# A change to a kernel

A Trainium2 kernel in raw Bass. Each change is traced through the code before it is run; then its result is given, and at the end why.

## The inputs

From the reference program:

~~~python
D_MODEL = 1024
BATCH = 1
SEQ = 256
DEPTH = 2
CHUNK = 64
EPS = 1e-6
ROPE_BASE = 10000.0
RET_HEADS = 4
RET_DIM = 128
RET_VDIM = 128
ATT_HEADS = 8
ATT_DIM = 64
ATT_LEFT_CHUNKS = 8
REL_CLIP = 128
REL_SIZE = CHUNK - 1 + REL_CLIP + 1
SB_HEADS = 16
SB_DIM = 64
SB_BLOCK = 128
N_EXPERTS = 16
N_GROUPS = 4
TOP_K = 2
D_EXPERT = 512
N_EVEN = (DEPTH + 1) // 2
N_ODD = DEPTH // 2
RET_W = RET_HEADS * RET_DIM
RET_VW = RET_HEADS * RET_VDIM
ATT_W = ATT_HEADS * ATT_DIM
EVEN_IN = 2 * RET_W + 2 * RET_VW + 3 * ATT_W
EVEN_MIX = RET_VW + ATT_W
EVEN_SPLITS = (RET_W, 2 * RET_W, 2 * RET_W + RET_VW, 2 * RET_W + 2 * RET_VW,
               2 * RET_W + 2 * RET_VW + ATT_W, 2 * RET_W + 2 * RET_VW + 2 * ATT_W)
SB_W = SB_HEADS * SB_DIM
ODD_IN = 3 * SB_W
HEAD_DIM = 64
N_A_LAYERS = DEPTH // 2
N_B_LAYERS = DEPTH - N_A_LAYERS
MEM_LEN = 256
MEM_HEADS = 4
MEM_W = MEM_HEADS * HEAD_DIM
RWKV_HEADS = (D_MODEL - MEM_W) // HEAD_DIM
RWKV_W = RWKV_HEADS * HEAD_DIM
BLOCK = 128
def setup_inputs(seed=0):
    out = dict(first_inputs(seed))
    for name, value in second_inputs(seed + 1).items():
        if name != "x":
            out[name + "_2"] = value
    return out
def setup_inputs(seed=0):
    import zlib
    import numpy as np
    out = dict(_drawn_inputs(seed))
    spreads = {}
    factors = {'att_q_norm_g': 8.0,
     'att_k_norm_g': 3.64,
     'ffn_pre_norm_2': 4.765,
     'mix_norm_2': 3.517,
     'ffn_post_norm_2': 5.769,
     'mem_norm_2': 8.0,
     'mem_q_norm_2': 8.0,
     'mem_k_norm_2': 8.0,
     'a_w_up_2': 5.368,
     'a_a0_2': 3.176,
     'a_kk_scale_2': 64.0,
     'a_k_a_2': 6.016,
     'a_lnx_g_2': 52.633,
     'a_lnx_b_2': 64.0,
     'b_q_norm_2': 8.0,
     'kv_norm_2': 22.355,
     'kv_k_norm_2': 21.697,
     'rel_bias_2': 17.36}
    for name, (base, spread) in spreads.items():
        noise = np.random.default_rng([zlib.crc32(name.encode()), seed]).standard_normal(out[name].shape)
        drawn = base * np.exp(spread * noise) if base else spread * noise
        out[name] = __import__('jax').numpy.asarray(drawn.astype(out[name].dtype))
    for name, factor in factors.items():
        out[name] = (out[name] * factor).astype(out[name].dtype)
    return out
~~~

## The kernel

This version passes the check below. Parts that the changes do not touch are left out, as marked.

~~~python
from contextlib import ExitStack
import math
import numpy as np
import concourse.bass as bass
from concourse import mybir
F32 = mybir.dt.float32
F32R = mybir.dt.float32r
BF16 = mybir.dt.bfloat16
U32 = mybir.dt.uint32
ALU = mybir.AluOpType
ACT = mybir.ActivationFunctionType
AX = mybir.AxisListType
P = 128
T = 256
NT = T // P
D = 1024
KD = D // P
# ... lines 18 to 21 left out
PIECE = 2048
CHUNK = 64
EVEN_W = 3584
# ... lines 25 to 32 left out
ADA_W = 6 * D
ADA_HALF = ADA_W // 2
ADA_PIECES = KD * ADA_W // PIECE
ADA_PER_ROW = ADA_W // PIECE
# ... lines 37 to 42 left out
    same = (i[:, None] // CHUNK) == (i[None, :] // CHUNK)
    jj, tt = i[:, None], i[None, :]
# ... lines 45 to 83 left out
class Plan:
    def __init__(self):
        self.pieces = []
# ... lines 87 to 92 stand in the diff
        self.gemm_chunks = self.gemm_pieces = self.swi_chunks = self.split = 0
    def add(self, kind, what, free):
        s = self.slot
        self.loads[s] += 1
        self.pieces.append(dict(kind=kind, what=what, slot=s, after=[self.held[s]], landed=16 * self.loads[s]))
        self.held[s] = free
        self.slot = (s + 1) % RAW
    def rwkv(self):
# ... lines 101 to 113 stand in the diff
        self.swi[name] = dict(base=self.swi_chunks, n=n, first=len(self.pieces), no=len(self.swi), split=self.split)
# ... lines 115 to 118 left out
        for kind, c in order:
            self.split += 1
            self.add(kind, (name, c), ("w_lo", self.split))
# ... lines 122 to 130 stand in the diff
    p.gemm("odd_out", D)
# ... lines 132 to 145 left out
PL = plan()
SWIGLUS = list(PL.swi)
HT, XN, PROJ, ROWS, WORK = 0, 2048, 4096, 11264, 15360
# ... lines 149 to 151 left out
JOB_BASE = {"att": 0, "mem0": 16, "mem1": 24, "dil": 32}
def build(nc, a, out):
    ctx = ExitStack()
    with ctx:
        def sb(name, shape, dt=F32):
            return ctx.enter_context(nc.sbuf_tensor(name, shape, dt))
        sems = {}
        def sem(name):
            if name not in sems:
                sems[name] = ctx.enter_context(nc.semaphore(name))
            return sems[name]
# ... lines 163 to 176 left out
        mcols = sb("mcols", [P, 2, 4, KD])
        mgain = sb("mgain", [P, 4, KD])
        cact = sb("cact", [P, KD])
        tiny = sb("tiny", [P, 162])
# ... lines 181 to 184 left out
        psum = ctx.enter_context(nc.psum_tensor("psum", [P, 8, 512], F32))
        def bank(b, n=1):
            return psum[:, b, :] if n == 1 else psum[:, b:b + n, :].rearrange("p b n -> p (b n)")
        def view(off, *dims):
            n = int(np.prod(dims))
            v = pool[:, off:off + n]
            if len(dims) == 2:
                return v.rearrange("p (a b) -> p a b", a=dims[0])
            if len(dims) == 3:
                return v.rearrange("p (a b c) -> p a b c", a=dims[0], b=dims[1])
            return v
        off = 0
        K = {}
        for nm, w in (("ident", 128), ("ones", 128), ("neg_from", 128), ("neg_ones", 128), ("chunk_incl", 128),
                      ("head_ones", 128), ("head_cols", 2), ("lower", 16)):
            K[nm] = keep[:, off:off + w]
            off += w
        ident = K["ident"]
# ... lines 203 to 208 stand in the diff
            return ring[:, s * PIECE:(s + 1) * PIECE]
        rwkv_par = ring[:, 0:2 * PIECE]
        def bc(ap, shape):
            return ap.to_broadcast(shape)
        csilu = cact
# ... lines 214 to 270 left out
        F = view(PROJ, SHIFT_TILES, T)
        sh_tmp = [view(PROJ + 5632 + 260 * i, 260) for i in range(4)]
        W = [view(WORK + 1536 * i, 6, T) for i in range(6)]
        Wf = [view(WORK + 1536 * i, 1536) for i in range(6)]
        Fr, Fk, Fv = F[:, 0:6, :], F[:, 6:12, :], F[:, 12:18, :]
        rw_reset = view(XN, T)
        v_tok, b_tok, k_tok = (view(WORK + 1536 * i, NT, 768) for i in range(3))
# ... lines 278 to 292 stand in the diff
        v_d = view(PROJ + 1536, NT, 768)
# ... lines 294 to 299 left out
        def job(kind, h, t):
            half = slice(64 * (h % 2), 64 * (h % 2) + 64)
# ... lines 302 to 322 left out
        JOBS = {"att": [("att", h, t) for h in range(8) for t in range(NT)],
# ... lines 324 to 364 left out
        def moved(name, c):
            return EVAC[PL.gemms[name]["base"] + c]
# ... lines 367 to 414 left out
                sp.wait_ge(sem("ada_used"), ADA_PIECES + before)
# ... lines 416 to 460 left out
        def _(pl):
            pl.dma_start(cact[:, :], a["c"].rearrange("a (p t) -> p (a t)", t=KD)).then_inc(sem("c_in"), 16)
            pl.dma_start(x[:, :, :], a["x"].rearrange("a (t p) d -> p (a t) d", p=P)).then_inc(sem("x_in"), 16)
            pl.dma_start(keep[:, :], a["c_keep"]).then_inc(sem("keep_in"), 16)
            pl.dma_start(gcols[:, :, :], a["gain_cols"].rearrange("p (n k) -> p n k", k=KD)).then_inc(sem("cols_in"), 16)
            pl.dma_start(rcols[:, :], a["rwkv_cols"]).then_inc(sem("cols_in"), 16)
            pl.dma_start(gains64[:, :, :], a["gains64"].partition_broadcast(P).rearrange("p (n d) -> p n d", d=64))\
# ... lines 468 to 477 stand in the diff
            pl.dma_start(hot[0:12, 3, :], a["c_ban"]).then_inc(sem("hot_in"), 16)
            pl.dma_start(view(WORK + 4224, 2, 8), a["rel_t"].rearrange("(k p) n -> p k n", p=P)).then_inc(sem("hot_in"), 16)
            pl.dma_start(view(WORK + 4240, 12)[0:32, :], a["rel_bias_2"]).then_inc(sem("hot_in"), 16)
            pl.dma_start(view(WORK, 2176), a["c_even"]).then_inc(sem("even_in"), 16)
# ... lines 482 to 485 left out
            def toeplitz(dst, row, t):
                n = P * (t + 1)
# ... lines 488 to 493 stand in the diff
            pl.dma_start(anti, a["c_anti"]).then_inc(sem("anti_in"), 16)
            pl.wait_ge(sem("bias_in"), 256)
            pl.wait_ge(sem("even_in"), 16)
            for h in range(8):
                for t in range(NT):
                    b_ = bias_att(h, t)
                    pl.tensor_tensor(b_, b_, att_ban[:, 0:P] if t == 0 else att_ban[:, P:384], ALU.add)\
# ... lines 501 to 507 stand in the diff
            pl.wait_ge(sem("norm_T"), 4 * (NORMS.index("n_mix0") + 1))
# ... lines 509 to 520 left out
        def flat(v):
            return v if len(v.shape) == 2 else v.rearrange("p a b -> p (a b)")
# ... lines 523 to 547 left out
        for nm, bl in TRS.items():
            TR_BASE[nm] = n
            n += len(bl)
        def tr_counts(nm):
            e = TR_BASE[nm] + len(TRS[nm])
            return (e + 1) // 2, e // 2
        @block.tensor
        def _(pe):
            def landed(n):
                pe.wait_ge(sem(f"landed{PL.pieces[n]['slot']}"), PL.pieces[n]["landed"])
# ... lines 558 to 564 left out
                        pe.wait_ge(sem("tr_act" if e % 2 == 0 else "tr_dve"), e // 2 + 1)
# ... lines 566 to 571 left out
                    pe.wait_ge(sem("tr_act"), na)
# ... lines 573 to 586 left out
            def gemm(nm):
                g = PL.gemms[nm]
                for c in range(g["n"]):
                    G = g["base"] + c
                    kind = gemm_dst(nm, c)[0]
                    if G >= 4:
                        for e in EVAC[G - 4]:
                            pe.wait_ge(sem(e[0]), e[1])
# ... lines 595 to 601 stand in the diff
                        if kind in ("feat", "shift"):
                            for f in range(2):
                                dst = bank(pair + lo // 256)[:, T * f:T * f + T]
                                for k in range(ks):
                                    m = pe.matmul(dst, wt[:, k, P * f:P * f + P], hT[:, k, :], start=k == 0, stop=k == ks - 1)
                        else:
                            for t in range(NT):
                                for k in range(ks):
                                    m = pe.matmul(bank(pair + t)[:, lo:lo + cols], hT[:, k, P * t:P * t + P], wt[:, k, :],
                                                  start=k == 0, stop=k == ks - 1)
                        m.then_inc(sem("gemm_done"), 1)
# ... lines 613 to 664 left out
            def attention(kind, *ready):
# ... lines 666 to 668 left out
                for j in range(len(jobs) + 2):
# ... lines 670 to 690 left out
                    if 0 <= j - 1 < len(jobs):
# ... lines 692 to 696 left out
                        for sg_i, sg in enumerate(job(*jobs[j - 1])[0]):
                            for kt in range(len(sg["v"])):
                                o = T * sg_i + P * kt
                                m = pe.transpose(bank(4, 2)[:, P * k:P * k + P],
# ... lines 701 to 718 stand in the diff
            for k in range(2):
                m = pe.matmul(bank(6)[0:8, :], view(WORK + 4224, 2, 8)[:, k, :], hot[:, k, :], start=k == 0, stop=k == 1)
# ... lines 721 to 732 stand in the diff
# ... lines 733 to 757 left out
            def router(layer):
# ... lines 759 to 774 left out
                pe.wait_ge(sem("comb_act"), 4 * (layer + 1))
                pe.wait_ge(sem("comb_dve"), 4 * (layer + 1))
            norm("n_moe0")
            router(0)
# ... lines 779 to 785 stand in the diff
                pe.wait_ge(sem(e[0]), e[1])
            for s_ in range(18):
                if s_ < 16:
                    h = s_
                    half = slice(64 * (h % 2), 64 * (h % 2) + 64)
# ... lines 791 to 876 left out
            transposes("rw_v", ("rw_scaled", 1))
# ... lines 878 to 913 stand in the diff
                pe.wait_ge(sem("rw_state"), c + 1)
                if c > 0:
                    pe.wait_ge(sem("rw_y"), c)
# ... lines 917 to 924 left out
                pe.wait_ge(sem("rw_z"), c + 1)
# ... lines 926 to 930 left out
                rows = slice(q0, q0 + 64)
                for i in range(6):
                    cols = slice(P * i, P * i + P)
                    o = bank(6, 2)[:, cols]
# ... lines 935 to 963 stand in the diff
# ... lines 964 to 985 left out
        def _(act):
            done = [0]
            def step(ins):
                done[0] += 1
                ins.then_inc(sem("act_step"), 1)
                act.wait_ge(sem("act_step"), done[0])
# ... lines 992 to 1014 left out
            def gemm(nm):
                g = PL.gemms[nm]
                for c in range(g["n"]):
                    G = g["base"] + c
                    kind, dst = gemm_dst(nm, c)
                    if kind.startswith("resid"):
                        continue
                    act.wait_ge(sem("gemm_done"), PL.done_at[G])
                    ps = bank(2 * (G % 4))
                    if kind == "copy":
                        d = dst[:, 0, :]
                        act.activation(d, ps[:, 0:d.shape[1]], ACT.Copy).then_inc(sem("ev_act"), 1)
                    elif kind == "feat":
                        act.activation(flat(dst[:, 0:2, :]), ps, ACT.Copy,
                                       scale=0.125 if c < 2 else 1.0).then_inc(sem("ev_act"), 1)
                    elif kind == "kv":
                        for lo, hi, d, o in KV_PARTS[c]:
                            m = act.activation(d[:, 0, o:o + hi - lo], ps[:, lo:hi], ACT.Copy)
                        m.then_inc(sem("ev_act"), 1)
                    else:
                        for f in range(4):
                            n = 4 * c + f
                            if n > 3:
                                act.wait_ge(sem("shift_mixed"), n - 3)
                            tmp = sh_tmp[n % 4]
                            act.activation(tmp[:, 1:T + 1], bank(2 * (G % 4) + f // 2)[:, T * (f % 2):T * (f % 2) + T],
                                           ACT.Copy, scale=rcols[:, n:n + 1]).then_inc(sem("shift_mu"), 1)
# ... lines 1042 to 1046 left out
                        act.activation(dst, bank(4 + B % 4)[:, 0:P * len(srcs)], ACT.Copy).then_inc(sem("tr_act"), 1)
# ... lines 1048 to 1053 left out
                act.wait_ge(sem(f"landed{pc['slot']}"), pc["landed"] + 64 * turn)
                if not isinstance(n, int) or s["split"] + n > 2:
                    act.wait_ge(sem("w_used"), s["split"] + n - 2)
                act.activation(w_hi[:, r % 3, :], piece(s["first"] + r), ACT.Copy).then_inc(sem("w_split_hi"), 1)
# ... lines 1058 to 1089 left out
            def attention(kind):
                jobs, base = JOBS[kind], JOB_BASE[kind]
                for j in range(len(jobs) + 1):
                    J = base + j
                    if j < len(jobs):
# ... lines 1095 to 1099 left out
                        src = bank(2 * (j % 2), 2).rearrange("p (s n) -> p s n", n=T)[:, 0:len(segs), 0:n]
# ... lines 1101 to 1114 left out
            act.activation(csilu[:, :], cact[:, :], ACT.Silu).then_inc(sem("silu_done"), 1)
            def modulation(layer):
# ... lines 1117 to 1128 stand in the diff
                act.activation(xn[:, :, P * h:P * h + P], bank(2 + h % 2)[:, 0:T].rearrange("p (t n) -> p t n", t=NT),
                               ACT.Copy).then_inc(sem("ret_moved"), 1)
# ... lines 1131 to 1207 left out
            act.wait_ge(sem("rw_decayed"), 2)
# ... lines 1209 to 1223 stand in the diff
                act.activation(y_r[rows, t, :], bank(2, 2)[rows, 0:768], ACT.Copy).then_inc(sem("rw_y"), 1)
# ... lines 1225 to 1255 left out
        def _(dve):
            done = [0]
            def step(ins):
                done[0] += 1
                ins.then_inc(sem("dve_step"), 1)
                dve.wait_ge(sem("dve_step"), done[0])
# ... lines 1262 to 1279 left out
            def gemm(nm):
                g = PL.gemms[nm]
# ... lines 1282 to 1287 stand in the diff
                    if kind == "copy":
# ... lines 1289 to 1374 left out
                dve.tensor_tensor(w_lo[:, r % 3, :], piece(s["first"] + r), w_hi[:, r % 3, :].bitcast(F32),
                                  ALU.subtract).then_inc(sem("w_lo"), 1)
# ... lines 1377 to 1382 left out
            def swiglu(nm):
# ... lines 1384 to 1388 left out
                def product(c, q, n, e):
# ... lines 1390 to 1398 left out
                    dve.tensor_copy(flat(hid_hi[:, q % 2]), flat(h)).then_inc(sem("hid_round"), 1)
# ... lines 1400 to 1402 left out
                def ada_part(i, q):
                    dve.wait_ge(sem("ada1_landed"), 32 * i + 16 * q + 16)
                    half = acc[:, q * ADA_HALF:(q + 1) * ADA_HALF]
# ... lines 1406 to 1412 stand in the diff
                split_piece(nm, 4, 4)
# ... lines 1414 to 1435 left out
                for t in range(NT):
                    ps = bank(2 * t, 2)
                    if moe:
                        step(dve.tensor_tensor(xn[:, t, :], ps, grow[int(nm[-1])][1], ALU.mult))
                        m = dve.tensor_tensor(x[:, t, :], x[:, t, :], xn[:, t, :], ALU.add)
                    else:
# ... lines 1442 to 1454 stand in the diff
            dve.tensor_tensor(view(WORK + 4768, 512)[0:12, :], bank(7)[0:12, :], view(WORK + 2176, 4, 512)[0:12, 3, :],
                              ALU.add).then_inc(sem("bias_rows"), 1)
# ... lines 1457 to 1475 stand in the diff
            dve.wait_ge(sem("bias_out"), 32)
            for t in range(NT):
# ... lines 1478 to 1486 left out
                step(dve.tensor_tensor(r[3], x2, co, ALU.mult))
# ... lines 1488 to 1493 stand in the diff
                if h > 1:
# ... lines 1495 to 1511 left out
            def router(layer):
# ... lines 1513 to 1547 left out
                for b in range(1, 8, 2):
                    dve.wait_ge(sem("comb_ps"), 8 * layer + b + 1)
                    dve.tensor_copy(flat(comb_b[:, 2 * b:2 * b + 2, :]), bank(b)).then_inc(sem("comb_dve"), 1)
            split_piece("moe0", 0, 0)
            norm("n_moe0")
            split_h("moe0")
# ... lines 1554 to 1560 stand in the diff
            step(dve.memset(sb_zero, 0.0))
# ... lines 1562 to 1666 left out
            levels = par[:, 3072:3712].rearrange("p (l n) -> p l n", l=5)
# ... lines 1668 to 1704 stand in the diff
                t, q0 = c // 2, 64 * (c % 2)
                rows = slice(q0, q0 + 64)
                dve.wait_ge(sem("rw_z_ps"), c + 1)
                dve.wait_ge(sem("rw_u"), 6)
                dve.tensor_tensor(Z, bank(0, 2)[:, 0:768], U[:, t, :], ALU.add).then_inc(sem("rw_z"), 1)
# ... lines 1710 to 1720 left out
                for e in range(2):
                    hf = slice(64 * e, 64 * e + 64)
# ... lines 1723 to 1744 stand in the diff
            for t in range(NT):
                m = dve.tensor_reduce(hss[:, 12 * t:12 * t + 12], ys[t], AX.X, ALU.add)
# ... lines 1747 to 1845 left out
~~~

## The check

Each version is built for the chip and then run in the instruction-level simulator with its race detector on. The run must end, and the outputs must be finite and agree with the reference within bounds. A version can fail by a data race, a semaphore race, a deadlock, NaN or inf, wrong values, a read of memory that it has not written, or a refusal by the build. The simulator fills memory that was never written with NaN and refuses most reads of bytes that still belong to an earlier tile.

## Change 1, to the kernel above

~~~diff
--- before.py
+++ after.py
@@ -87,6 +87,7 @@
         self.held = [None] * RAW
         self.loads = [0] * RAW
         self.slot = 0
+        self.ada_order = []
         self.gemms = {}
         self.done_at = []
         self.swi = {}
@@ -101,13 +102,22 @@
         self.pieces.append(dict(kind="rwkv", what=0, slot=0, after=[self.held[0], self.held[1]], landed=0))
         self.held[0] = self.held[1] = ("rwkv_over", 1)
         self.slot = 2
-    def gemm(self, name, width, cols=256):
-        g = dict(base=self.gemm_chunks, n=-(-width // 512), width=width, first=len(self.pieces), cols=cols)
+    def ada(self, row, third):
+        self.ada_order.append((len(self.pieces), row, third))
+        self.add("ada", ADA_PER_ROW * row + third, ("ada_used", len(self.ada_order)))
+    def gemm(self, name, width, cols=256, between=()):
+        g = dict(base=self.gemm_chunks, n=-(-width // 512), width=width, pieces=[], cols=cols)
+        between = list(between)
         for o in range(0, width, cols):
             self.gemm_pieces += 1
+            g["pieces"].append(len(self.pieces))
             self.add("gemm", (name, o), ("gemm_done", self.gemm_pieces))
+            if between:
+                self.ada(*between.pop(0))
             if (o + cols) % 512 == 0 or o + cols >= width:
                 self.done_at.append(self.gemm_pieces)
+        for part in between:
+            self.ada(*part)
         self.gemm_chunks += g["n"]
         self.gemms[name] = g
     def swiglu(self, name, n):
@@ -122,9 +132,9 @@
         self.swi_chunks += n
 def plan():
     p = Plan()
-    for b in range(ADA_PIECES):
-        p.add("ada", b, ("ada_used", b + 1))
-    p.gemm("even_in", EVEN_W)
+    for row in range(KD):
+        p.ada(row, 0)
+    p.gemm("even_in", EVEN_W, between=[(row, third) for row in range(KD) for third in (1, 2)])
     p.gemm("even_out", D)
     p.swiglu("moe0", MOE_CHUNKS)
     p.gemm("odd_in", ODD_W)
@@ -203,6 +213,7 @@
         hT = view(HT, KD, T)
         xn = view(XN, NT, D)
         acc = view(PROJ, ADA_W)
+        acc_0 = [view(PROJ, PIECE), view(ROWS, PIECE), view(ROWS + PIECE, PIECE)]
         grow = [[view(ROWS + 2048 * l + 1024 * j, D) for j in range(2)] for l in range(2)]
         def piece(n):
             s = PL.pieces[n]["slot"]
@@ -278,15 +289,16 @@
         TT = view(ROWS, 6, 4, P)
         U = view(WORK + 6144, NT, 768)
         gate = view(HT, NT, 768)
-        t_lt = view(PROJ + 3072, 4, P)
-        t_t = view(PROJ + 3584, 4, P)
-        t_x = view(PROJ + 4096, 4, P)
-        t_lm = view(PROJ + 4608, 4, P)
+        t_lt = [view(PROJ + 3072, 4, P), view(PROJ + 5632, 4, P)]
+        t_t = [view(PROJ + 3584, 4, P), view(PROJ + 6144, 4, P)]
+        t_x = [view(PROJ + 4096, 4, P), view(PROJ + 6656, 4, P)]
+        t_lm = [view(PROJ + 4608, 4, P), view(XN, 4, P)]
+        t_m = [view(PROJ + 5120, 4, P), view(XN + D, 4, P)]
         Z = view(PROJ + 3072, 768)
         SA = view(PROJ + 5632, NT, 768)
         state = view(ROWS + 3072, 6, P)
-        bm = view(PROJ + 4608, 4, P)
-        km = view(HT + 1536, 4, P)
+        bm = [view(PROJ + 4608, 4, P), view(PROJ + 3072, 4, P)]
+        km = [view(HT + 1536, 4, P), view(PROJ + 3584, 4, P)]
         y_r = xn[:, :, 0:768]
         yc = view(PROJ + 3072, NT, 768)
         kd_t = view(PROJ, 6, T)
@@ -468,10 +480,13 @@
               .then_inc(sem("cols_in"), 16)
             pl.dma_start(router_b[:, :], a["router_b"].partition_broadcast(P)).then_inc(sem("cols_in"), 16)
             pl.dma_start(router_w[:, :, :], a["router_w"].rearrange("(k p) n -> p k n", p=P)).then_inc(sem("cols_in"), 16)
-            pl.memset(acc, 0.0).then_inc(sem("acc_zero"), 1)
+            for part in acc_0:
+                pl.memset(part, 0.0).then_inc(sem("acc_zero"), 1)
             pl.memset(zbf[:, :], 0.0).then_inc(sem("zbf_zero"), 1)
-            pl.wait_ge(sem("acc_zero"), 1)
-            pl.dma_start(acc[0:1, :], a["ada_b"][0:1, :]).then_inc(sem("ada_b_in"), 16)
+            pl.wait_ge(sem("acc_zero"), 3)
+            for third, part in enumerate(acc_0):
+                pl.dma_start(part[0:1, :], a["ada_b"][0:1, third * PIECE:(third + 1) * PIECE])\
+                  .then_inc(sem("ada_b_in"), 16)
             hot = view(WORK + 2176, 4, 512)
             pl.dma_start(hot[:, 0:2, :], a["c_hot_rel"].rearrange("(k p) n -> p k n", p=P)).then_inc(sem("hot_in"), 16)
             pl.dma_start(hot[0:32, 2, :], a["c_hot_t5"]).then_inc(sem("hot_in"), 16)
@@ -488,6 +503,7 @@
                 src = bass.AP(tensor=scratch_bias.tensor, offset=row * 512 + 128 - P * t, ap=[[1, P], [1, n]])
                 return pl.dma_start(dst, src)
             pl.wait_ge(sem("gemm_done"), PL.done_at[PL.gemms["even_in"]["base"] + 6])
+            pl.wait_ge(sem("mod_rows"), 1)
             for h in range(8):
                 for t in range(NT):
                     toeplitz(bias_att(h, t), h, t).then_inc(sem("bias_in"), 16)
@@ -501,7 +517,7 @@
                       .then_inc(sem("bias_banned"), 1)
             pl.wait_ge(sem("x_new"), 1)
             pl.memset(acc, 0.0).then_inc(sem("acc_zero"), 1)
-            pl.wait_ge(sem("acc_zero"), 2)
+            pl.wait_ge(sem("acc_zero"), 4)
             pl.dma_start(acc[0:1, :], a["ada_b"][1:2, :]).then_inc(sem("ada_b_in"), 16)
             pl.wait_ge(sem("x_new"), 4)
             pl.dma_start(memx, a["mem_2"].rearrange("a (t p) d -> p (a t) d", p=P)).then_inc(sem("mem_in"), 16)
@@ -595,7 +611,7 @@
                     pair, cols = 2 * (G % 4), g["cols"]
                     ks = PIECE // cols
                     for o in range(512 * c, min(512 * c + 512, g["width"]), cols):
-                        no = g["first"] + o // cols
+                        no = g["pieces"][o // cols]
                         landed(no)
                         wt = piece(no).rearrange("p (k n) -> p k n", k=ks)
                         lo = o - 512 * c
@@ -701,18 +717,21 @@
                                                  att_p[:, (j - 1) % 2, o:o + P], ident)
                                 k += 1
                         m.then_inc(sem("att_pt"), 1)
-            def modulation(layer):
-                for j, part in enumerate((0, 1, 3, 4)):
+            def modulation(layer, columns, rows):
+                def sums(col, n):
+                    third, o = col // PIECE, col % PIECE
+                    return acc_0[third][:, o:o + n] if layer == 0 else acc[:, col:col + n]
+                for j in columns:
                     for k in range(KD):
-                        o = D * part + P * k
-                        m = pe.matmul(bank(4)[:, KD * j + k:KD * j + k + 1], acc[:, o:o + P], K["ones"][:, 0:1],
+                        m = pe.matmul(bank(4)[:, KD * j + k:KD * j + k + 1], sums(D * (0, 1, 3, 4)[j] + P * k, P),
+                                      K["ones"][:, 0:1], start=True, stop=True)
+                m.then_inc(sem("mod_cols"), 1)
+                for j in rows:
+                    for h in range(2):
+                        m = pe.matmul(bank(2 * j + h), K["ones"], sums(D * (2, 5)[j] + 512 * h, 512),
                                       start=True, stop=True)
-                m.then_inc(sem("mod_cols"), 1)
-                for j, part in enumerate((2, 5)):
-                    for h in range(2):
-                        o = D * part + 512 * h
-                        m = pe.matmul(bank(2 * j + h), K["ones"], acc[:, o:o + 512], start=True, stop=True)
-                m.then_inc(sem("mod_rows"), 1)
+                if rows:
+                    m.then_inc(sem("mod_rows"), 1)
             pe.wait_ge(sem("keep_in"), 16)
             pe.wait_ge(sem("hot_in"), 80)
             hot = view(WORK + 2176, 4, 512)
@@ -721,12 +740,18 @@
             m.then_inc(sem("bias_ps"), 1)
             pe.matmul(bank(7)[0:12, :], view(WORK + 4240, 12)[0:32, :], hot[0:32, 2, :], start=True, stop=True)\
               .then_inc(sem("bias_ps"), 1)
-            pe.wait_ge(sem("ada_used"), ADA_PIECES)
-            modulation(0)
+            pe.wait_ge(sem("ada_used"), KD)
+            modulation(0, (0, 1), ())
             norm("n_even")
             pe.wait_ge(sem("mod_moved"), 1)
             gemm("even_in")
+            pe.wait_ge(sem("ada_used"), ADA_PIECES)
+            for e in moved("even_in", 6) + moved("even_in", 5) + moved("even_in", 4) + moved("even_in", 3):
+                pe.wait_ge(sem(e[0]), e[1])
+            modulation(0, (2, 3), (0, 1))
             pe.wait_ge(sem("rotated"), 1)
+            pe.wait_ge(sem("mod_moved"), 2)
+            pe.wait_ge(sem("mod_rows_in"), 2)
             transposes("ret_qk")
             transposed("ret_qk")
             for h in range(5):
@@ -779,7 +804,7 @@
             swiglu("moe0")
             pe.wait_ge(sem("ada_used"), ADA_PIECES + ADA_HALVES)
             pe.wait_ge(sem("x_new"), 2)
-            modulation(1)
+            modulation(1, (0, 1, 2, 3), (0, 1))
             norm("n_odd")
             gemm("odd_in")
             for e in moved("odd_in", 5):
@@ -878,36 +903,48 @@
             transposes("rw_b")
             transposes("rw_k")
             transposed("rw_k")
-            for i in range(6):
-                if i > 0:
-                    pe.wait_ge(sem("rw_u"), i)
-                if i > 0:
-                    pe.wait_ge(sem("rw_t"), i)
-                halves = [slice(64 * e, 64 * e + 64) for e in range(2)]
-                for e in range(2):
-                    for t in range(NT):
-                        tk = slice(P * t, P * t + P)
-                        bT, kkT, kT = W[5][halves[e], i, tk], W[3][halves[e], i, tk], Fk[halves[e], i, tk]
-                        pe.matmul(bank(e)[:, P * t:P * t + P], bT, kkT, start=True, stop=True)
-                        pe.matmul(bank(e)[:, T + P * t:T + P * t + P], kkT, bT, start=True, stop=True)
-                        m = pe.matmul(bank(2 + e)[:, P * t:P * t + P], kT, kkT, start=True, stop=True)
-                m.then_inc(sem("rw_l_ps"), 1)
+            halves = [slice(64 * e, 64 * e + 64) for e in range(2)]
+            for g in range(3):
+                for s in range(2):
+                    i = 2 * g + s
+                    if g > 0:
+                        pe.wait_ge(sem("rw_t"), i - 1)
+                        pe.wait_ge(sem("rw_u"), i - 1)
+                    for e in range(2):
+                        for t in range(NT):
+                            tk = slice(P * t, P * t + P)
+                            bT, kkT, kT = W[5][halves[e], i, tk], W[3][halves[e], i, tk], Fk[halves[e], i, tk]
+                            pe.matmul(bank(3 * s + e)[:, P * t:P * t + P], bT, kkT, start=True, stop=True)
+                            pe.matmul(bank(3 * s + e)[:, T + P * t:T + P * t + P], kkT, bT, start=True, stop=True)
+                            m = pe.matmul(bank((3 * s + 2, 6 + s)[e])[:, P * t:P * t + P], kT, kkT, start=True, stop=True)
+                    m.then_inc(sem("rw_l_ps"), 1)
                 for l in range(5):
-                    pe.wait_ge(sem("rw_lm"), 5 * i + l + 1)
-                    for m4 in range(4):
-                        m = pe.matmul(bank(4)[:, P * m4:P * m4 + P], t_lm[:, m4, :], t_t[:, m4, :], start=True, stop=True)
-                    m.then_inc(sem("rw_x_ps"), 1)
-                    pe.wait_ge(sem("rw_x"), 5 * i + l + 1)
-                    for m4 in range(4):
-                        pe.matmul(bank(5)[:, P * m4:P * m4 + P], TT[:, i, m4, :], t_x[:, m4, :], start=True, stop=True)
-                        m = pe.matmul(bank(6)[:, P * m4:P * m4 + P], t_x[:, m4, :], TT[:, i, m4, :], start=True, stop=True)
-                    m.then_inc(sem("rw_tx_ps"), 1)
-                pe.wait_ge(sem("rw_m"), i + 1)
-                for e in range(2):
-                    for t in range(NT):
-                        m = pe.matmul(bank(7)[:, P * t + 64 * e:P * t + 64 * e + 64], t_lm[:, 2 * e + t, :],
-                                      v_tok[:, t, P * i + 64 * e:P * i + 64 * e + 64], start=True, stop=True)
-                m.then_inc(sem("rw_u_ps"), 1)
+                    n = 10 * g + 2 * l
+                    for s in range(2):
+                        pe.wait_ge(sem("rw_lm"), n + s + 1)
+                        for m4 in range(4):
+                            m = pe.matmul(bank(3 * s)[:, P * m4:P * m4 + P], t_lm[s][:, m4, :], t_t[s][:, m4, :],
+                                          start=True, stop=True)
+                        m.then_inc(sem("rw_x_ps"), 1)
+                    for s in range(2):
+                        pe.wait_ge(sem("rw_x"), n + s + 1)
+                        if l == 0:
+                            pe.wait_ge(sem("rw_m"), 2 * g + s + 1)
+                        for m4 in range(4):
+                            cols = slice(P * m4, P * m4 + P)
+                            if l < 4:
+                                pe.matmul(bank(3 * s + 1)[:, cols], TT[:, 2 * g + s, m4, :], t_x[s][:, m4, :],
+                                          start=True, stop=True)
+                            m = pe.matmul(bank(3 * s + 2)[:, cols], t_x[s][:, m4, :], TT[:, 2 * g + s, m4, :],
+                                          start=True, stop=True)
+                        m.then_inc(sem("rw_tx_ps"), 1)
+                    if l == 0:
+                        for s in range(2):
+                            i = 2 * g + s
+                            for m4 in range(4):
+                                m = pe.matmul(bank(6 + s)[:, P * m4:P * m4 + P], t_m[s][:, m4, :],
+                                              v_tok[:, m4 % 2, P * i:P * i + P], start=True, stop=True)
+                            m.then_inc(sem("rw_u_ps"), 1)
             pe.wait_ge(sem("rw_u"), 6)
             for c in range(4):
                 t, q0 = c // 2, 64 * (c % 2)
@@ -935,29 +972,31 @@
                     pe.matmul(o, b_tok[rows, t, cols], SA[rows, t, cols], start=True, stop=False)
                     m = pe.matmul(o, k_tok[rows, t, cols], v_tok[rows, t, cols], start=False, stop=True)
                 m.then_inc(sem("rw_new_ps"), 1)
-            for i in range(6):
-                if i > 0:
-                    pe.wait_ge(sem("rw_bk"), i)
-                pe.wait_ge(sem("rw_y"), 4)
-                pe.wait_ge(sem("rw_z"), 4)
-                for e in range(2):
-                    half = slice(64 * e, 64 * e + 64)
-                    for t in range(NT):
-                        tk = slice(P * t, P * t + P)
-                        pe.matmul(bank(e)[:, P * t:P * t + P], W[5][half, i, tk], Fr[half, i, tk], start=True, stop=True)
-                        m = pe.matmul(bank(2 + e)[:, P * t:P * t + P], Fk[half, i, tk], Fr[half, i, tk],
-                                      start=True, stop=True)
-                m.then_inc(sem("rw_bk_ps"), 1)
-                pe.wait_ge(sem("rw_bk"), i + 1)
-                if i > 0:
-                    pe.wait_ge(sem("rw_yadd"), i)
-                for e in range(2):
-                    for t in range(NT):
-                        o = bank(4)[:, P * t + 64 * e:P * t + 64 * e + 64]
-                        hs = slice(P * i + 64 * e, P * i + 64 * e + 64)
-                        pe.matmul(o, bm[:, 2 * e + t, :], SA[:, t, hs], start=True, stop=False)
-                        m = pe.matmul(o, km[:, 2 * e + t, :], v_tok[:, t, hs], start=False, stop=True)
-                m.then_inc(sem("rw_g2_ps"), 1)
+            pe.wait_ge(sem("rw_y"), 4)
+            pe.wait_ge(sem("rw_z"), 4)
+            for i in range(7):
+                if i < 6:
+                    if i > 1:
+                        pe.wait_ge(sem("rw_bk"), i - 1)
+                    for e in range(2):
+                        half = slice(64 * e, 64 * e + 64)
+                        for t in range(NT):
+                            tk, o = slice(P * t, P * t + P), bank(2 * (i % 2) + e)
+                            pe.matmul(o[:, P * t:P * t + P], W[5][half, i, tk], Fr[half, i, tk], start=True, stop=True)
+                            m = pe.matmul(o[:, T + P * t:T + P * t + P], Fk[half, i, tk], Fr[half, i, tk],
+                                          start=True, stop=True)
+                    m.then_inc(sem("rw_bk_ps"), 1)
+                if i >= 1:
+                    i1 = i - 1
+                    pe.wait_ge(sem("rw_bk"), i1 + 1)
+                    if i1 > 1:
+                        pe.wait_ge(sem("rw_yadd"), i1 - 1)
+                    pair = slice(P * i1, P * i1 + P)
+                    for m4 in range(4):
+                        o = bank(4 + i1 % 2)[:, P * m4:P * m4 + P]
+                        pe.matmul(o, bm[i1 % 2][:, m4, :], SA[:, m4 % 2, pair], start=True, stop=False)
+                        m = pe.matmul(o, km[i1 % 2][:, m4, :], v_tok[:, m4 % 2, pair], start=False, stop=True)
+                    m.then_inc(sem("rw_g2_ps"), 1)
             transposes("a_mix", ("rw_out", 1))
             transposed("a_mix")
             gemm("a_out")
@@ -1117,12 +1156,12 @@
                 act.wait_ge(sem("mod_rows"), layer + 1)
                 for j in range(2):
                     act.activation(grow[layer][j], bank(2 * j, 2), ACT.Copy).then_inc(sem("mod_rows_in"), 1)
-            modulation(0)
             norm("n_even")
             gemm("even_in")
             act.wait_ge(sem("ev_act"), 7)
             act.wait_ge(sem("ev_dve"), 7)
             act.activation(proj_e[:, :, 1536:2048], proj_e[:, :, 1536:2048], ACT.Silu).then_inc(sem("even_gate"), 1)
+            modulation(0)
             transposes("ret_qk")
             for h in range(4):
                 act.wait_ge(sem("ret_pv"), h + 1)
@@ -1209,15 +1248,23 @@
             act.activation(Wf[0], Wf[2], ACT.Exp, scale=-DECAY).then_inc(sem("rw_dec"), 1)
             for nm in ("rw_v", "rw_b", "rw_k"):
                 transposes(nm)
-            for i in range(6):
+            for g in range(3):
                 for l in range(5):
-                    act.wait_ge(sem("rw_x_ps"), 5 * i + l + 1)
-                    if 5 * i + l > 0:
-                        act.wait_ge(sem("rw_tx_ps"), 5 * i + l)
-                    act.activation(flat(t_x), bank(4), ACT.Copy).then_inc(sem("rw_x"), 1)
-                act.wait_ge(sem("rw_u_ps"), i + 1)
-                act.activation(U[:, :, P * i:P * i + P], bank(7)[:, 0:T].rearrange("p (t n) -> p t n", t=NT),
-                               ACT.Copy).then_inc(sem("rw_u"), 1)
+                    for s in range(2):
+                        n = 10 * g + 2 * l + s
+                        act.wait_ge(sem("rw_x_ps"), n + 1)
+                        if n > 1:
+                            act.wait_ge(sem("rw_tx_ps"), n - 1)
+                        act.activation(flat(t_x[s]), bank(3 * s), ACT.Copy).then_inc(sem("rw_x"), 1)
+                    if l == 0:
+                        for s in range(2):
+                            i = 2 * g + s
+                            act.wait_ge(sem("rw_u_ps"), i + 1)
+                            src = bank(6 + s).rearrange("p (e t n) -> p e t n", e=2, t=NT)
+                            for e in range(2):
+                                o = P * i + 64 * e
+                                m = act.activation(U[:, :, o:o + 64], src[:, e, :, 64 * e:64 * e + 64], ACT.Copy)
+                            m.then_inc(sem("rw_u"), 1)
             for c in range(4):
                 t, rows = c // 2, slice(64 * (c % 2), 64 * (c % 2) + 64)
                 act.wait_ge(sem("rw_y_ps"), c + 1)
@@ -1282,6 +1329,9 @@
                 for c in range(g["n"]):
                     G = g["base"] + c
                     kind, dst = gemm_dst(nm, c)
+                    if nm == "even_in":
+                        for n in range(KD + 2 * c, KD + 2 * c + 2):
+                            ada_piece(n)
                     dve.wait_ge(sem("gemm_done"), PL.done_at[G])
                     pair = 2 * (G % 4)
                     ps = bank(pair + 1)
@@ -1406,7 +1456,7 @@
                     dve.scalar_tensor_tensor(out=half, in0=ada1, scalar=csilu[:, bass.ds(i, 1)], in1=half,
                                              op0=ALU.mult, op1=ALU.add).then_inc(sem("ada_used"), 1)
                 if nm == "moe0":
-                    dve.wait_ge(sem("ada_b_in"), 32)
+                    dve.wait_ge(sem("ada_b_in"), 64)
                 for r in (1, 2, 3):
                     split_piece(nm, r, r)
                 product(0, 0, 1, 0)
@@ -1442,13 +1492,23 @@
                         m = dve.scalar_tensor_tensor(out=x[:, t, :], in0=ps, scalar=0.5, in1=x[:, t, :],
                                                      op0=ALU.mult, op1=ALU.add)
                     m.then_inc(sem("x_new" if t else "x_part"), 1)
-            def mod_cols(layer):
-                dve.wait_ge(sem("mod_cols"), layer + 1)
-                step(dve.tensor_copy(mcols[:, layer].rearrange("p j k -> p (j k)"), bank(4)[:, 0:4 * KD]))
-                for j in range(2):
+            def mod_cols(layer, halves, n):
+                dve.wait_ge(sem("mod_cols"), n)
+                for j in halves:
+                    m = dve.tensor_copy(mcols[:, layer, 2 * j:2 * j + 2].rearrange("p j k -> p (j k)"),
+                                        bank(4)[:, 2 * KD * j:2 * KD * j + 2 * KD])
+                step(m)
+                for j in halves:
                     m = dve.scalar_tensor_tensor(out=mgain[:, 2 * layer + j, :], in0=mcols[:, layer, 1 + 2 * j, :],
                                                  scalar=1.0, in1=gcols[:, layer + 2 * j, :], op0=ALU.add, op1=ALU.mult)
                 m.then_inc(sem("mod_moved"), 1)
+            def ada_piece(n):
+                no, row, third = PL.ada_order[n]
+                dve.wait_ge(sem(f"landed{PL.pieces[no]['slot']}"), PL.pieces[no]["landed"])
+                if row > 0:
+                    dve.wait_ge(sem("ada_used"), n if third == 0 else n - 1)
+                dve.scalar_tensor_tensor(out=acc_0[third], in0=piece(no), scalar=csilu[:, row:row + 1], in1=acc_0[third],
+                                         op0=ALU.mult, op1=ALU.add).then_inc(sem("ada_used"), 1)
             dve.wait_ge(sem("bias_ps"), 2)
             dve.wait_ge(sem("hot_in"), 80)
             dve.tensor_copy(view(WORK + 4256, 512)[0:8, :], bank(6)[0:8, :]).then_inc(sem("bias_rows"), 1)
@@ -1457,19 +1517,15 @@
             dve.wait_ge(sem("cols_in"), 80)
             dve.tensor_scalar(omu[:, :], rcols[:, 0:SHIFT_TILES], -1.0, 1.0, ALU.mult, ALU.add).then_inc(sem("hid_ready"), 1)
             dve.wait_ge(sem("silu_done"), 1)
-            dve.wait_ge(sem("ada_b_in"), 16)
-            for b in range(ADA_PIECES):
-                t, q = b // ADA_PER_ROW, b % ADA_PER_ROW
-                dve.wait_ge(sem(f"landed{PL.pieces[b]['slot']}"), PL.pieces[b]["landed"])
-                part = acc[:, q * PIECE:(q + 1) * PIECE]
-                if b >= ADA_PER_ROW:
-                    dve.wait_ge(sem("ada_used"), b - ADA_PER_ROW + 1)
-                dve.scalar_tensor_tensor(out=part, in0=piece(b), scalar=csilu[:, t:t + 1], in1=part,
-                                         op0=ALU.mult, op1=ALU.add).then_inc(sem("ada_used"), 1)
-            mod_cols(0)
+            dve.wait_ge(sem("ada_b_in"), 48)
+            for n in range(KD):
+                ada_piece(n)
+            mod_cols(0, (0,), 1)
             dve.wait_ge(sem("keep_in"), 16)
             norm("n_even")
             gemm("even_in")
+            for n in range(KD + 14, ADA_PIECES):
+                ada_piece(n)
             dve.wait_ge(sem("ev_act"), 7)
             dve.wait_ge(sem("ev_dve"), 7)
             dve.wait_ge(sem("even_in"), 16)
@@ -1488,6 +1544,7 @@
                 dve.tensor_tensor(x1, r[0], r[1], ALU.subtract)
                 step(dve.tensor_tensor(x2, r[2], r[3], ALU.add))
             dve.memset(tiny[:, 160:161], 0.0).then_inc(sem("rotated"), 1)
+            mod_cols(0, (1,), 2)
             transposes("ret_qk")
             for h in range(4):
                 dve.wait_ge(sem("ret_scores"), h + 1)
@@ -1554,7 +1611,7 @@
             router(0)
             dve.memset(tiny[:, 160:161], 0.0).then_inc(sem("moe_ready"), 1)
             swiglu("moe0")
-            mod_cols(1)
+            mod_cols(1, (0, 1), 3)
             dve.wait_ge(sem("mod_rows_in"), 4)
             norm("n_odd")
             gemm("odd_in")
@@ -1668,37 +1725,44 @@
             lvl0_t, lvl0, strict = par[:, 3712:3840], par[:, 3840:3968], par[:, 3968:4096]
             def four(m_):
                 return bc(m_.unsqueeze(1), [P, 4, P])
-            for i in range(6):
+            def masks(i):
+                s = i % 2
                 dve.wait_ge(sem("rw_l_ps"), i + 1)
-                pv = psum[:, 0:2, 0:T].rearrange("p e (t n) -> p e t n", t=NT)
-                lo_ = psum[:, 0:2, T:2 * T].rearrange("p e (t n) -> p e t n", t=NT)
-                if i > 0:
-                    dve.wait_ge(sem("rw_u_ps"), i)
-                if i == 0:
-                    dve.wait_ge(sem("tr_act"), tr_counts("rw_v")[0])
-                    dve.wait_ge(sem("tr_act"), tr_counts("rw_k")[0])
-                m = None
-                lt4 = t_lt.rearrange("p (e t) n -> p e t n", e=2)
-                x4 = t_lm.rearrange("p (e t) n -> p e t n", e=2)
+                pv = psum[:, 3 * s:3 * s + 2, 0:T].rearrange("p e (t n) -> p e t n", t=NT)
+                lo_ = psum[:, 3 * s:3 * s + 2, T:2 * T].rearrange("p e (t n) -> p e t n", t=NT)
+                lt4 = t_lt[s].rearrange("p (e t) n -> p e t n", e=2)
+                x4 = t_lm[s].rearrange("p (e t) n -> p e t n", e=2)
                 for e in range(2):
                     dve.tensor_tensor(lt4[:, e], pv[:, e], bc(strict.unsqueeze(1), [P, 2, P]), ALU.mult)
                     m = dve.tensor_tensor(x4[:, e], lo_[:, e], bc(lvl0.unsqueeze(1), [P, 2, P]), ALU.mult)
                 step(m)
-                step(dve.tensor_tensor(t_t, four(ident), t_lm, ALU.subtract))
-                step(dve.tensor_tensor(t_lm, t_lt, four(lvl0_t), ALU.mult))
-                step(dve.tensor_tensor(TT[:, i], four(ident), t_lm, ALU.subtract))
+                step(dve.tensor_tensor(t_t[s], four(ident), t_lm[s], ALU.subtract))
+                step(dve.tensor_tensor(t_lm[s], t_lt[s], four(lvl0_t), ALU.mult))
+                step(dve.tensor_tensor(TT[:, i], four(ident), t_lm[s], ALU.subtract))
+                dve.tensor_tensor(t_lm[s], t_lt[s], four(levels[:, 0, :]), ALU.mult).then_inc(sem("rw_lm"), 1)
+                if i > 1:
+                    dve.wait_ge(sem("rw_u_ps"), i - 1)
+                for e in range(2):
+                    src = bank((3 * s + 2, 6 + s)[e])[:, 0:T].rearrange("p (t n) -> p t n", t=NT)
+                    m = dve.tensor_tensor(t_m[s][:, 2 * e:2 * e + 2], src, bc(strict.unsqueeze(1), [P, 2, P]), ALU.mult)
+                m.then_inc(sem("rw_m"), 1)
+            dve.wait_ge(sem("tr_act"), tr_counts("rw_v")[0])
+            dve.wait_ge(sem("tr_act"), tr_counts("rw_k")[0])
+            for g in range(3):
+                masks(2 * g)
+                masks(2 * g + 1)
                 for l in range(5):
-                    dve.tensor_tensor(t_lm, t_lt, four(levels[:, l, :]), ALU.mult).then_inc(sem("rw_lm"), 1)
-                    dve.wait_ge(sem("rw_tx_ps"), 5 * i + l + 1)
-                    dve.tensor_tensor(flat(t_t), flat(t_t), bank(5), ALU.subtract)
-                    step(dve.tensor_tensor(TT[:, i].rearrange("p m n -> p (m n)"), TT[:, i].rearrange("p m n -> p (m n)"),
-                                           bank(6), ALU.subtract))
-                for e in range(2):
-                    m = dve.tensor_tensor(x4[:, e], psum[:, 2 + e, 0:T].rearrange("p (t n) -> p t n", t=NT),
-                                          bc(strict.unsqueeze(1), [P, 2, P]), ALU.mult)
-                m.then_inc(sem("rw_m"), 1)
-                dve.wait_ge(sem("rw_m"), i + 1)
-                dve.memset(tiny[:, 161:162], 0.0).then_inc(sem("rw_t"), 1)
+                    for s in range(2):
+                        tt = flat(TT[:, 2 * g + s])
+                        dve.wait_ge(sem("rw_tx_ps"), 10 * g + 2 * l + s + 1)
+                        if l < 4:
+                            dve.tensor_tensor(flat(t_t[s]), flat(t_t[s]), bank(3 * s + 1), ALU.subtract)
+                            step(dve.tensor_tensor(tt, tt, bank(3 * s + 2), ALU.subtract))
+                            dve.tensor_tensor(t_lm[s], t_lt[s], four(levels[:, l + 1, :]), ALU.mult)\
+                               .then_inc(sem("rw_lm"), 1)
+                        else:
+                            dve.tensor_tensor(tt, tt, bank(3 * s + 2), ALU.subtract).then_inc(sem("rw_t"), 1)
+            dve.wait_ge(sem("rw_t"), 6)
             step(dve.memset(SA, 0.0))
             dve.memset(tiny[:, 161:162], 0.0).then_inc(sem("rw_state"), 1)
             for c in range(4):
@@ -1723,22 +1787,26 @@
                     st = state[hf, :, hf]
                     m = dve.tensor_tensor(st, st, bc(pend[hf, :, c:c + 1], [64, 6, 64]), ALU.mult)
                 m.then_inc(sem("rw_state"), 1)
-            for i in range(6):
-                dve.wait_ge(sem("rw_bk_ps"), i + 1)
-                if i > 0:
+            inc = bc(K["chunk_incl"].unsqueeze(1), [P, 2, P])
+            for i in range(7):
+                if i < 6:
+                    dve.wait_ge(sem("rw_bk_ps"), i + 1)
+                    if i > 1:
+                        dve.wait_ge(sem("rw_g2_ps"), i - 1)
+                    for e in range(2):
+                        src = bank(2 * (i % 2) + e).rearrange("p (m n) -> p m n", m=4)
+                        dve.tensor_tensor(bm[i % 2][:, 2 * e:2 * e + 2], src[:, 0:2], inc, ALU.mult)
+                        m = dve.tensor_tensor(km[i % 2][:, 2 * e:2 * e + 2], src[:, 2:4], inc, ALU.mult)
+                    m.then_inc(sem("rw_bk"), 1)
+                if i >= 1:
                     dve.wait_ge(sem("rw_g2_ps"), i)
-                for e in range(2):
-                    inc = bc(K["chunk_incl"].unsqueeze(1), [P, 2, P])
-                    dve.tensor_tensor(bm[:, 2 * e:2 * e + 2, :], psum[:, e, 0:T].rearrange("p (t n) -> p t n", t=NT),
-                                      inc, ALU.mult)
-                    m = dve.tensor_tensor(km[:, 2 * e:2 * e + 2, :], psum[:, 2 + e, 0:T].rearrange("p (t n) -> p t n", t=NT),
-                                          inc, ALU.mult)
-                m.then_inc(sem("rw_bk"), 1)
-                dve.wait_ge(sem("rw_g2_ps"), i + 1)
-                dve.wait_ge(sem("rw_y"), 4)
-                yy = y_r[:, :, P * i:P * i + P]
-                dve.tensor_tensor(yy, yy, bank(4)[:, 0:T].rearrange("p (t n) -> p t n", t=NT), ALU.add)\
-                   .then_inc(sem("rw_yadd"), 1)
+                    dve.wait_ge(sem("rw_y"), 4)
+                    src = bank(4 + (i - 1) % 2).rearrange("p (e t n) -> p e t n", e=2, t=NT)
+                    for e in range(2):
+                        o = P * (i - 1) + 64 * e
+                        m = dve.tensor_tensor(y_r[:, :, o:o + 64], y_r[:, :, o:o + 64], src[:, e, :, 64 * e:64 * e + 64],
+                                              ALU.add)
+                    m.then_inc(sem("rw_yadd"), 1)
             dve.wait_ge(sem("rw_yadd"), 6)
             ys = [y_r[:, t, :].rearrange("p (h d) -> p h d", h=12) for t in range(NT)]
             ycs = [yc[:, t, :].rearrange("p (h d) -> p h d", h=12) for t in range(NT)]
~~~

### Trace

1. Inventory in diff order.
 - Plan: `ada_order` added, `ada(row, third)` added, `gemm` gains `between` and a `pieces` list. `plan` places 8 third-0 pieces first and 16 others among the 14 even_in pieces.
 - Views: `acc_0` at PROJ, ROWS and ROWS+2048. `t_lt`, `t_t`, `t_x`, `t_lm`, `bm`, `km` become pairs, and a pair `t_m` is added.
 - Pool: three memsets, three `ada_b_in` DMAs, a `mod_rows` wait before `toeplitz`, and `acc_zero` 4.
 - PE: piece lookup, split `modulation`, paired inverse loop on banks 0-7, pipelined bk/g2 loop on banks 0-5.
 - ACT: `modulation(0)` moves after the gate; `t_x`/U evacuation by pairs.
 - DVE: `ada_piece`, `mod_cols(layer, halves, n)`, `masks`, the level loop, the bk/yadd loop, `ada_b_in` 48 and 64.

2. Plan counts. 3584/256 = 14 gemm pieces, so 14 ada entries are popped and 2 trail: 8+14+2 = 24. DVE takes n 0..7, then `range(KD + 2 * c, KD + 2 * c + 2)` for c 0..6, i.e. 8..21, then 22 and 23. The order equals `ada_order`, so `("ada_used", len(self.ada_order))` names the right increment. `what` remains 3·row+third, the old numbering.

3. Can the ring deadlock? Before evacuating chunk c, DVE needs ada 9+2c, at piece index 11+4c. For c=0 that is index 11, behind g0, a8 and g1. For c=6 it is index 35. The slots needed were last held by earlier indices, whose users are ada pieces already consumed or gemm pieces of chunk c at most. Besides its landed pieces, PE chunk G waits only for evacuation G-4. No cycle forms. The SP loop itself is left out.

4. Accumulator dependency. At n=8 and 9 row is 0, so no wait. At n=10 (row 1, third 1) the previous writer is n=8, value 9, and the code waits n-1 = 9. For third 0 it waits n. The last, n=23, waits 22, which is n=21 done. Closed by `n if third == 0 else n - 1`.

5. Bias row. Memsets bring `acc_zero` to 3, which is waited. Three DMAs total 48 and DVE waits 48, so all landed. Layer 1 adds one each: 4 and 64, matching the edited waits.

6. Overwriting of acc_0. Third 0 is PROJ..+2048, inside the projection output. `modulation(0, (0, 1), ())` reads columns 0..2047 only, all third 0, and PE issues it before even_in; matmuls complete in program order, so any `gemm_done` covers those reads. The projection is 7168 wide, ending at ROWS exactly, so thirds 1 and 2 survive. Part 2 is third 1 offset 0, part 3 offset 1024, parts 4 and 5 lie in third 2. ACT writes `grow[0]` over ROWS after `mod_rows`, the last matmul. The toeplitz writes wait `mod_rows` too. The rotation temporaries `r` are not printed, so their place cannot be compared.

7. Second modulation banks. Rows use banks 0-3 and columns bank 4. Chunks 3,4,5,6 sit in banks 6-7, 0-1, 2-3, 4-5, and PE waits for all four. DVE then reads `bank(4)` columns 16..31, which j=2,3 wrote at 8j+k. PE waits `mod_moved` 2 and `mod_rows_in` 2 before transposes. `mod_cols` values run 1, 2, 3 in both places. `mod_moved` now ends at 3; a wait inside the omitted norm bodies cannot be seen.
 Is there a cycle? DVE sets `rotated` before `mod_cols(0, (1,), 2)`; PE needs only ada 24 and evacuations for its modulation. ACT waits for PE, having completed its evacuations. None.

8. Paired views. t_lt[1], t_t[1], t_x[1] cover PROJ+5632..7168, the later SA. t_lm[1] is XN..512 and t_m[1] XN+1024..1536, both under later `y_r`. DVE starts `masks` after all three token transposes and after `rw_l_ps`, so `Fv` is consumed. t_m[0] starts at PROJ+5120, just past the end of F; no printed later line reads what it held. SA is cleared only after `rw_t` 6, which follows the last `rw_tx_ps`, hence the last t_x[1] read. y_r follows `rw_state`, later still.

9. First group on PE. s=0 fills banks 0,1,2,6; s=1 fills 3,4,5,7. The e=0 and e=1 products occupy different row groups; do they share a bank? `(3 * s + 2, 6 + s)[e]` and `3 * s + e` keep them apart, so the row-tile collision does not arise.
 At l=0, PE writes bank 0 after `rw_lm` 1, which follows DVE's stepped reads of banks 0 and 1. Banks 1/2 wait `rw_m` 1, banks 4/5 wait `rw_m` 2, and banks 6/7 follow both. DVE may read bank 2 or 6 while PE writes bank 0: different banks.

10. Levels. `rw_lm` comes to 2 from masks and 8 from l 0..3, i.e. 10 per group. PE waits 10g+2l+s+1: 1,2,3,4 … 9,10, then 11 in g=1 from `masks(2)`. DVE waits `rw_tx_ps` n+1, which follows every PE read of t_lm, t_t, t_x and TT. t_t is unstepped, but the later TT op is stepped before `rw_lm`, and VectorE's queue is strict FIFO, so both updates precede the signal. At l=4 no t_t update is needed because TT alone is used afterwards.
 ACT: n=2 waits `rw_tx_ps` 1, the reader of the same t_x[0]; n=29 waits 28.

11. Group turnover. i=2 waits `rw_t` 1 and `rw_u` 1: bank 2 read by DVE, bank 6 by ACT, bank 0 through the earlier `rw_x` wait. i=5 waits 4 and 4. `masks(2)` waits `rw_u_ps` 1 before rewriting t_m[0], and i=5 waits 4. `v_tok[:, m4 % 2, …]` matches m4 = 2e+t, and ACT takes only the diagonal 64-column block. Values agree with the former narrower products.

12. State phase start. TT is complete at `rw_t` 6, then `rw_state` 1 rises; PE's first printed wait in c=0 is `rw_state` 1. Bank 5 was read by DVE before it, banks 6-7 by ACT before `rw_u` 6.

13. bk/g2 loop. Halves go to banks 0/1 or 2/3, again apart. i=2 waits `rw_bk` 1; i=5 waits 4. g2 for i1=2 waits `rw_yadd` 1 before reusing bank 4. DVE i=2 waits `rw_g2_ps` 1 before bm[0]; at i=6 only yadd remains, with `rw_g2_ps` 6. Each m4 start/stop pair is consecutive, so a later start clearing the bank's bits (as the Trainium skill's PSUM page describes) touches only finished sums. bm[1]/km[1] overlay Z; PE's Z reads precede `rw_bk_ps`. `yc` overlays them only after `rw_yadd` 6.

14. Legality. Every new DVE operation has at most one PSUM input, and all outputs to SBUF are fp32 of matching shapes.

15. Weighing. No printed line yields a fault. The riskiest new access is keeping acc_0[1..2] alive in ROWS during even_in; the printed overlaps close by `pl.wait_ge(sem("mod_rows"), 1)` and ACT's `mod_rows` wait. Unseen temporaries and norm waits leave some risk. The forecast is a pass.

Verdict before the run: it passes the check (chance of passing: 80 in 100).

### Result

The version passed the check.

## Why change 1 passed

A near version failed with a data race:

~~~text
PsumBankConflict: PSUM bank conflict (core 0): PE WRITE(psum) and the earlier PE WRITE(psum) both use PSUM bank 2, partitions 0-31, and nothing orders them: the earlier instruction is PE instruction #10529 and engine PE is only synchronized with PE instructions through #10523. PSUM collision: two Tensor Engine matmuls from different row tiles (stationary operands at SBUF partitions 0 and 64, tiling mode 64x128) write the same PSUM bank quadrant (partitions 0-127 and 0-127) without ordering. The PE array runs different row tiles of one tiling mode concurrently; on trn2 this is NRT error 1004 (PSUM_COLLISION) at 4 or more fp32 columns per matmul and silently wrong sums at 1-2 columns.
[cut]
~~~

From that version to this one:

~~~diff
--- before.py
+++ after.py
@@ -910,4 +910,5 @@
                     if g > 0:
                         pe.wait_ge(sem("rw_t"), i - 1)
+                        pe.wait_ge(sem("rw_u"), i - 1)
                     for e in range(2):
                         for t in range(NT):
@@ -916,6 +917,5 @@
                             pe.matmul(bank(3 * s + e)[:, P * t:P * t + P], bT, kkT, start=True, stop=True)
                             pe.matmul(bank(3 * s + e)[:, T + P * t:T + P * t + P], kkT, bT, start=True, stop=True)
-                            o = P * (2 * e + t)
-                            m = pe.matmul(bank(3 * s + 2)[:, o:o + P], kT, kkT, start=True, stop=True)
+                            m = pe.matmul(bank((3 * s + 2, 6 + s)[e])[:, P * t:P * t + P], kT, kkT, start=True, stop=True)
                     m.then_inc(sem("rw_l_ps"), 1)
                 for l in range(5):
@@ -942,6 +942,4 @@
                         for s in range(2):
                             i = 2 * g + s
-                            if g > 0:
-                                pe.wait_ge(sem("rw_u"), i - 1)
                             for m4 in range(4):
                                 m = pe.matmul(bank(6 + s)[:, P * m4:P * m4 + P], t_m[s][:, m4, :],
@@ -984,8 +982,7 @@
                         half = slice(64 * e, 64 * e + 64)
                         for t in range(NT):
-                            tk, o = slice(P * t, P * t + P), P * (2 * e + t)
-                            pe.matmul(bank(2 * (i % 2))[:, o:o + P], W[5][half, i, tk], Fr[half, i, tk],
-                                      start=True, stop=True)
-                            m = pe.matmul(bank(2 * (i % 2) + 1)[:, o:o + P], Fk[half, i, tk], Fr[half, i, tk],
+                            tk, o = slice(P * t, P * t + P), bank(2 * (i % 2) + e)
+                            pe.matmul(o[:, P * t:P * t + P], W[5][half, i, tk], Fr[half, i, tk], start=True, stop=True)
+                            m = pe.matmul(o[:, T + P * t:T + P * t + P], Fk[half, i, tk], Fr[half, i, tk],
                                           start=True, stop=True)
                     m.then_inc(sem("rw_bk_ps"), 1)
@@ -1746,6 +1743,8 @@
                 if i > 1:
                     dve.wait_ge(sem("rw_u_ps"), i - 1)
-                dve.tensor_tensor(t_m[s], bank(3 * s + 2).rearrange("p (m n) -> p m n", m=4), four(strict), ALU.mult)\
-                   .then_inc(sem("rw_m"), 1)
+                for e in range(2):
+                    src = bank((3 * s + 2, 6 + s)[e])[:, 0:T].rearrange("p (t n) -> p t n", t=NT)
+                    m = dve.tensor_tensor(t_m[s][:, 2 * e:2 * e + 2], src, bc(strict.unsqueeze(1), [P, 2, P]), ALU.mult)
+                m.then_inc(sem("rw_m"), 1)
             dve.wait_ge(sem("tr_act"), tr_counts("rw_v")[0])
             dve.wait_ge(sem("tr_act"), tr_counts("rw_k")[0])
@@ -1789,5 +1788,5 @@
                     m = dve.tensor_tensor(st, st, bc(pend[hf, :, c:c + 1], [64, 6, 64]), ALU.mult)
                 m.then_inc(sem("rw_state"), 1)
-            inc = four(K["chunk_incl"])
+            inc = bc(K["chunk_incl"].unsqueeze(1), [P, 2, P])
             for i in range(7):
                 if i < 6:
@@ -1795,7 +1794,9 @@
                     if i > 1:
                         dve.wait_ge(sem("rw_g2_ps"), i - 1)
-                    dve.tensor_tensor(bm[i % 2], bank(2 * (i % 2)).rearrange("p (m n) -> p m n", m=4), inc, ALU.mult)
-                    dve.tensor_tensor(km[i % 2], bank(2 * (i % 2) + 1).rearrange("p (m n) -> p m n", m=4), inc, ALU.mult)\
-                       .then_inc(sem("rw_bk"), 1)
+                    for e in range(2):
+                        src = bank(2 * (i % 2) + e).rearrange("p (m n) -> p m n", m=4)
+                        dve.tensor_tensor(bm[i % 2][:, 2 * e:2 * e + 2], src[:, 0:2], inc, ALU.mult)
+                        m = dve.tensor_tensor(km[i % 2][:, 2 * e:2 * e + 2], src[:, 2:4], inc, ALU.mult)
+                    m.then_inc(sem("rw_bk"), 1)
                 if i >= 1:
                     dve.wait_ge(sem("rw_g2_ps"), i)
~~~

The likeliest place to break was the half-width matmuls of the paired inverse. With `halves[e]`, e=0 takes its operands from partitions 0-63 and e=1 from 64-127. These are two row tiles, each writing all 128 partitions of its PSUM output.

The rule is in both the message and the Trainium skill's PSUM page: matmuls from different row tiles of one tiling mode must not write one bank and quadrant unordered. Program order on PE does not prevent it. The two sources agree on error 1004.

Here `bank((3 * s + 2, 6 + s)[e])` gives the kT products banks 2 and 6, or 5 and 7, and `bank(3 * s + e)` separates the rest. The near version put both halves in `bank(3 * s + 2)`. Its message names bank 2 and operands at partitions 0 and 64, so the pair is likely the s=0 kT products.

Its later loop shared `bank(2 * (i % 2))` too, but would have met bank 0 first. `bank(2 * (i % 2) + e)` closes that one.

Because bank 6+s now carries a product as well as U, `rw_u` is waited before the products. The kernel before the change was protected by `bank(e)` and `bank(2 + e)`.

The trace in hindsight. The forecast was right. Step 9 decided it: it asked whether the e=0 and e=1 row groups share a bank, listed banks 0,1,2,6 and 3,4,5,7, and closed on the printed lines. Step 13 did the same for the bk loop, and step 11 covered bank 6 through `rw_u`. Steps 3, 6 and 7 rested partly on left-out lines: the SP loop, the rotation temporaries and the norm waits. Step 8 left `rw_reset = view(XN, T)`, which t_lm[1] overlays, unexamined; its uses are not printed. The pass settles these doubts for the simulator only. Step 10 leans on VectorE queue order for the unstepped t_t update; what the chip does there is not run.

To carry over. When matmuls with half-partition operands are repacked into fewer PSUM banks, check that slices starting at partitions 0 and 64, in one tiling mode, never write one bank and quadrant unordered, and that every reused bank's last reader is waited for before the moved write.
